# Transformer block with rotary attention heads, state-space groups and gated merge

A Trainium2 kernel in Tile, and a series of changes to it. Each change is traced through the code, then its result is given.

The kernel streams fp32 weights from DRAM, splits each block into a rounded `hi` and a remainder `lo`, and multiplies them on the tensor engine into four `mm` PSUM banks. Head and group streams issue the projections. Their slower side work (rotary, softmax, scan, decays, normalization) sits in generators held in the list `pending`. Each `project` call first takes two steps of the generator at the front of `pending`, so the Python order of these steps fixes which write stands before which read, and semaphores are derived from that order. The attention output `oT` and the state-space output `ym` are projected, gated, merged and projected once more, then normalized and stored row block by row block.

## The inputs

The reference program's inputs, by name, type and shape:

~~~text
x: float32 [1, 256, 2048]
positions: int32 [1, 256]
norm_w: float32 [1, 2048]
w_in: float32 [1, 2048, 24640]
conv_w: float32 [1, 4, 6144]
conv_b: float32 [1, 6144]
dt_bias: float32 [1, 64]
a_log: float32 [1, 64]
d_skip: float32 [1, 64]
ssd_norm_w: float32 [1, 4096]
w_attn_br: float32 [1, 1024, 2048]
w_ssd_br: float32 [1, 4096, 2048]
gate_b: float32 [1, 2, 2048]
w_out: float32 [1, 2048, 2048]
final_norm_w: float32 [2048]
~~~

## The kernel

This version passes the check below.

~~~python
import math
from contextlib import ExitStack
import numpy as np
import concourse.bacc as bacc
import concourse.bass as bass
import concourse.tile as tile
from concourse import mybir
from concourse.bass_utils import run_bass_kernel_spmd
from concourse.masks import make_identity
from concourse._compat import with_exitstack
F32 = mybir.dt.float32
FR = mybir.dt.float32r
BF = mybir.dt.bfloat16
I32 = mybir.dt.int32
AF = mybir.ActivationFunctionType
OP = mybir.AluOpType
PSUM = bass.MemoryType.PSUM
P = 128
S = 256
DM = 2048
KT = DM // P
HEADS = 8
NG = 3
HD = 128
GROUPS = 8
GH = 8
SSD_HEADS = GROUPS * GH
ROT = 32
CONV = 4
EPS = 1e-5
SCALE = HD ** -0.5
NEG = -1e30
C1 = 6.28125
C2 = 1.93500518798828125e-3
C3 = 3.0133989639580249786376953125e-07
C4 = 2.0 * math.pi - C1 - C2 - C3
ROUND = 12582912.0
PI_LOW = 3.1415925
HALF = 2048.0
WARM = 10
@with_exitstack
def block_kernel(ctx: ExitStack, tc: tile.TileContext, a: dict, out: bass.AP):
    nc = tc.nc
    act, dve, pe, sp, pool = nc.scalar, nc.vector, nc.tensor, nc.sync, nc.gpsimd
    consts = ctx.enter_context(tc.tile_pool(name="consts", bufs=1))
    big = ctx.enter_context(tc.tile_pool(name="big", bufs=1))
    wts = ctx.enter_context(tc.tile_pool(name="wts", bufs=2))
    work = ctx.enter_context(tc.tile_pool(name="work", bufs=1))
    psum = ctx.enter_context(tc.tile_pool(name="psum", bufs=1, space=PSUM))
    cs_dram = nc.dram_tensor("cs_rows", (SSD_HEADS, S), F32, kind="Internal").ap()
    def ps(name, cols, bufs):
        return psum.tile([P, cols], F32, name=name, bufs=bufs)
    def ps_main():
        return ps("mm", 512, 4)
    def ps_tp():
        return ps("tp", 512, 1)
    def ps_o():
        return ps("po", 512, 1)
    def ps_sc():
        return ps("sc", 512, 2)
    def w_tile(name, cols, bufs):
        return work.tile([P, cols], F32, name=name, bufs=bufs)
    def g1():
        return w_tile("g1", 256, 4)
    def s1():
        return w_tile("s1", 256, 3)
    def small(name, eng=pool):
        t = consts.tile(list(a[name].shape), F32, name=name + "_sb")
        eng.dma_start(t, a[name])
        return t
    def every_row(dst, name, eng=pool):
        src = a[name]
        eng.dma_start(dst, bass.AP(tensor=src.tensor, offset=src.offset, ap=[[0, dst.shape[0]], [1, src.shape[1]]]))
    pending = []
    def step(n=2):
        for _ in range(n):
            if pending:
                try:
                    next(pending[0])
                except StopIteration:
                    pending.pop(0)
    def flush():
        while pending:
            step()
    def weights(src, parts=1):
        cols = src.free_size()
        with tc.high_priority(offset=100000):
            raw = wts.tile([P, 1024], F32, name="raw", bufs=5)
            hi = wts.tile([P, 1024], FR, name="hi", bufs=4)
            lo = wts.tile([P, 1024], FR, name="lo", bufs=4)
            for i in range(parts):
                c = slice(i * cols // parts, (i + 1) * cols // parts)
                sp.dma_start(raw[:, c], src[:, c])
                act.copy(hi[:, c], raw[:, c])
                dve.tensor_sub(lo[:, c], raw[:, c], hi[:, c].bitcast(F32))
        return hi, lo
    def project(src, rhs, n=KT):
        step()
        pt = ps_main()
        for k in range(n):
            if k % 8 == 0:
                hi, lo = weights(src[:, k:k + 8].rearrange("p k c -> p (k c)"))
            w = slice(k % 8 * P, (k % 8 + 1) * P)
            pe.matmul(pt, hi[:, w], rhs[:, k].rearrange("p a t -> p (a t)"), start=k == 0, stop=False)
            pe.matmul(pt[:, :S], lo[:, w], rhs[:, k, 0], start=False, stop=k == n - 1)
        return pt
    NBK = 512
    def tokens(src, lhs, n=KT):
        po = [ps_main(), ps_main()]
        for kc in range(n // 2):
            if kc % 2 == 0:
                step()
            hi, lo = weights(src[kc])
            for k in range(2):
                kk = kc * 2 + k
                w = slice(k * NBK, (k + 1) * NBK)
                for t in range(2):
                    tk = slice(t * P, (t + 1) * P)
                    pe.matmul(po[t], lhs[:, kk, 0, tk], hi[:, w], start=kk == 0, stop=False)
                    pe.matmul(po[t], lhs[:, kk, 0, tk], lo[:, w], start=False, stop=False)
                    pe.matmul(po[t], lhs[:, kk, 1, tk], hi[:, w], start=False, stop=kk == n - 1)
        return po
    def evac(dst, pt, scale=1.0):
        tmp = g1()
        if scale != 1.0:
            act.mul(tmp, pt[:, S:], scale)
            dve.scalar_tensor_tensor(dst, pt[:, :S], scale, tmp, op0=OP.mult, op1=OP.add)
        else:
            act.copy(tmp, pt[:, S:])
            dve.tensor_add(dst, pt[:, :S], tmp)
    def silu_half(dst, half):
        th = g1()
        act.activation(th, half, AF.Tanh)
        dve.scalar_tensor_tensor(dst, th, 1.0, half, op0=OP.add, op1=OP.mult)
    def split(dst, src):
        act.copy(dst[:, 0], src)
        dve.tensor_sub(dst[:, 1], src, dst[:, 0].bitcast(F32))
    with tc.high_priority(offset=100000):
        nw = small("norm_w", sp)
    ones = consts.tile([P, P], F32, name="ones")
    dve.memset(ones, 1.0)
    with tc.high_priority(offset=100000):
        first = consts.tile([P, 1], F32, name="first")
        act.activation(first, ones[:, :1], AF.Copy)
    ident = consts.tile([P, P], F32, name="ident")
    make_identity(nc, ident)
    warm = ps_main()
    for _ in range(WARM):
        pe.matmul(warm[:, :P], ones, ones, start=True, stop=True)
    xs = big.tile([P, KT, 2, S], FR, name="xs")
    xw = big.tile([P, KT, S], F32, name="xw", tag="ysum")
    xsq = big.tile([P, KT, S], F32, name="xsq", tag="oT")
    xu = big.tile([P, KT, 2, S], FR, name="xu", tag="ym")
    def load_x(i):
        k = slice(2 * i, 2 * i + 2)
        with tc.high_priority(offset=100000):
            for part in ((slice(0, 1), slice(1, 2)) if i == 0 else (k,)):
                sp.dma_start(xw[:, part], a["xT"][:, part])
        act.activation(xsq[:, k], xw[:, k], AF.Square)
        if i:
            pool.tensor_add(xsq[:, 0:2], xsq[:, 0:2], xsq[:, k])
        with tc.high_priority(offset=100000):
            for part in ((slice(0, 1), slice(1, 2)) if i == 0 else (k,)):
                for kk in range(part.start, part.stop):
                    dve.tensor_scalar(xw[:, kk], xw[:, kk], nw[:, kk:kk + 1], None, op0=OP.mult)
                act.copy(xu[:, part, 0], xw[:, part])
                dve.tensor_sub(xu[:, part, 1], xw[:, part], xu[:, part, 0].bitcast(F32))
    def rsqrt_mean(dst, total, n, tmp, tmp2):
        dve.tensor_scalar(tmp, total, 1.0 / n, EPS, op0=OP.mult, op1=OP.add)
        act.activation(tmp2, tmp, AF.Sqrt)
        dve.reciprocal(dst, tmp2)
        dve.tensor_mul(tmp2, tmp, dst)
        dve.scalar_tensor_tensor(tmp2, tmp2, -0.5, dst, op0=OP.mult, op1=OP.mult)
        dve.scalar_tensor_tensor(dst, tmp2, 1.5, dst, op0=OP.add, op1=OP.mult)
    H = SSD_HEADS
    NV = NG * HD
    def apart(v):
        return v.rearrange("p (a h) -> p h a", h=2)
    def value_product(src, rhs, n, before=None):
        pv = [ps_main(), ps_main()]
        for kc in range(8):
            if before is not None:
                before(kc)
            hi, lo = weights(src[kc], 2 if before is not None and kc == 0 else 1)
            for k in range(2):
                kk = kc * 2 + k
                w = slice(k * n, (k + 1) * n)
                x_hi, x_lo = apart(rhs[:, kk, 0]), apart(rhs[:, kk, 1])
                for t in range(2):
                    pe.matmul(pv[t][:, :n], x_hi[:, t], hi[:, w], start=kk == 0, stop=False)
                    pe.matmul(pv[t][:, :n], x_hi[:, t], lo[:, w], start=False, stop=False)
                    pe.matmul(pv[t][:, :n], x_lo[:, t], hi[:, w], start=False, stop=kk == KT - 1)
        return pv
    def values(pv, scale=1.0):
        v = w_tile("v", 2 * NV, 1).rearrange("p (t c) -> p t c", t=2)
        for t in range(2):
            act.mul(v[:, t], pv[t][:, :NV], scale if isinstance(scale, float) else scale[t])
        return v
    tok = consts.tile([P, 5, H], F32, name="tok")
    dt_b = consts.tile([P, H], F32, name="dt_b")
    every_row(dt_b, "dt_bias")
    a_neg = small("a_log")
    pv0 = value_product(a["w_v0"], xu, NV + H, before=load_x)
    pool.tensor_add(xsq[:, 0], xsq[:, 0], xsq[:, 1])
    tot = ps_o()
    for t in range(2):
        pe.matmul(tot[:, t:t + 1], apart(xsq[:, 0])[:, t], ones[:, :1], start=True, stop=True)
    rcol = work.tile([P, 6], F32, name="rcol")
    rsqrt_mean(rcol[:, 0:2], tot[:, 0:2], DM, rcol[:, 2:4], rcol[:, 4:6])
    rstd = w_tile("prev", 512, 1)[:, :S]
    def rstd_rows():
        t = ps_tp()
        for i in range(2):
            pe.matmul(t[:, i * P:(i + 1) * P], rcol[:, i:i + 1].to_broadcast([P, P]), ident, start=True, stop=True)
        act.copy(apart(rstd), t[:, :S].rearrange("p (h a) -> p h a", h=2))
    def normalize():
        for _ in range(4):
            yield
        for i in range(4):
            k = slice(4 * i, 4 * i + 4)
            dve.tensor_mul(xw[:, k], xw[:, k], rstd[:, None, :].to_broadcast([P, 4, S]))
            act.copy(xs[:, k, 0], xw[:, k])
            dve.tensor_sub(xs[:, k, 1], xw[:, k], xs[:, k, 0].bitcast(F32))
            yield
    v0 = values(pv0, [rcol[:, 0:1], rcol[:, 1:2]])
    xv = w_tile("cb", S + P, 1)[:, :2 * H]
    for t in range(2):
        dve.scalar_tensor_tensor(xv[:, t * H:(t + 1) * H], pv0[t][:, NV:NV + H], rcol[:, t:t + 1], dt_b,
                                 op0=OP.mult, op1=OP.add)
    oT = big.tile([P, HEADS, 2, S], FR, name="oT", tag="oT")
    scratch = w_tile("four", 4 * S, 1)
    def step_sizes():
        e, r, s2, pol = (scratch[:, i * P:(i + 1) * P] for i in range(4))
        dve.scalar_tensor_tensor(e, xv, -1.0, xv, op0=OP.mult, op1=OP.max)
        act.activation(e, e, AF.Exp, scale=-1.0)
        dve.tensor_scalar(r, e, 2.0, None, op0=OP.add)
        dve.reciprocal(r, r)
        dve.tensor_mul(r, r, e)
        dve.tensor_mul(s2, r, r)
        dve.tensor_scalar(pol, s2, 2.0 / 15.0, None, op0=OP.mult)
        yield
        for n in (13, 11, 9, 7, 5, 3):
            dve.scalar_tensor_tensor(pol, pol, 2.0 / n, s2, op0=OP.add, op1=OP.mult)
        dve.scalar_tensor_tensor(pol, pol, 2.0, r, op0=OP.add, op1=OP.mult)
        dve.scalar_tensor_tensor(e, xv, 0.0, pol, op0=OP.max, op1=OP.add)
        act.activation(a_neg, a_neg, AF.Exp)
        dve.tensor_scalar(a_neg, a_neg, -1.0, None, op0=OP.mult)
        yield
    def decay_sums():
        e = scratch[:, :P]
        dp = ps_tp()
        for t in range(2):
            pe.transpose(dp[:H, t * P:(t + 1) * P], e[:, t * H:(t + 1) * H], ident)
        dt, cs, da = (scratch[:H, P + i * S:P + (i + 1) * S] for i in range(3))
        ex = scratch[:H, 7 * P:]
        act.copy(apart(dt), dp[:H, :S].rearrange("p (h a) -> p h a", h=2))
        yield
        dve.tensor_scalar(da, dt, a_neg, None, op0=OP.mult)
        for c in range(2):
            ch = slice(c * P, (c + 1) * P)
            dve.tensor_tensor_scan(cs[:, ch], ones[:H], da[:, ch], 0.0, op0=OP.mult, op1=OP.add)
        pool.dma_start(cs_dram, cs)
        dve.tensor_scalar(ex, cs[:, :P], -1.0, cs[:, P - 1:P], op0=OP.mult, op1=OP.add)
        yield
        yield
        yield
        t = ps_tp()
        for i, src in enumerate((dt[:, :P], dt[:, P:], cs[:, :P], cs[:, P:], ex)):
            pe.transpose(t[:, i * H:(i + 1) * H], src, ident[:H, :H])
        act.copy(tok, t[:, :5 * H].rearrange("p (i h) -> p i h", h=H))
        yield
    def room(name):
        return consts.tile(list(a[name].shape), F32, name=name + "_sb")
    freq, sign, tri, conv_w, conv_b, d_col, ssd_nw = late = [
        room(n) for n in ("inv_freq", "sign", "tri", "conv_w", "conv_b", "d_col", "ssd_norm_w")]
    mask = consts.tile([P, 2 * 512], BF, name="mask")
    def after_start(t):
        pool.tensor_copy(t, rcol[:t.shape[0], 0:1])
    def constants():
        mask_f = w_tile("cme", GH * P, 1)
        for t in (conv_w[:, 0, 0:1], conv_b[:, 0:1], mask_f[:, 0:1], freq):
            after_start(t)
        for t, n in zip(late, ("inv_freq", "sign", "tri", "conv_w", "conv_b", "d_col", "ssd_norm_w")):
            pool.dma_start(t, a[n])
        pool.dma_start(mask_f, a["mask"])
        yield
        act.mul(conv_w, conv_w, 0.5)
        act.mul(conv_b, conv_b, 0.5)
        act.copy(mask, mask_f)
        yield
    cosb = consts.tile([ROT, S], F32, name="cosb")
    sinb = consts.tile([ROT, S], F32, name="sinb")
    def angles():
        pi = work.tile([ROT, S], I32, name="pos_i", tag="za")
        every_row(pi, "pos")
        ang, n, nh = (s1()[:ROT] for _ in range(3))
        dve.tensor_scalar(ang, pi, freq, None, op0=OP.mult)
        dve.tensor_scalar(n, ang, 1.0 / (2.0 * math.pi), ROUND, op0=OP.mult, op1=OP.add)
        dve.tensor_scalar(n, n, ROUND, None, op0=OP.subtract)
        dve.tensor_scalar(nh, n, 1.0 / HALF, ROUND, op0=OP.mult, op1=OP.add)
        dve.tensor_scalar(nh, nh, ROUND, HALF, op0=OP.subtract, op1=OP.mult)
        dve.tensor_sub(n, n, nh)
        yield
        for c in (C1, C2, C3, C4):
            dve.scalar_tensor_tensor(ang, nh, -c, ang, op0=OP.mult, op1=OP.add)
            dve.scalar_tensor_tensor(ang, n, -c, ang, op0=OP.mult, op1=OP.add)
        dve.tensor_scalar(ang, ang, PI_LOW, -PI_LOW, op0=OP.min, op1=OP.max)
        act.activation(sinb, ang, AF.Sin)
        act.activation(cosb, ang, AF.Sin, scale=0.5)
        dve.tensor_scalar(sinb, sinb, sign, None, op0=OP.mult)
        dve.tensor_mul(cosb, cosb, cosb)
        dve.tensor_scalar(cosb, cosb, -2.0, 1.0, op0=OP.mult, op1=OP.add)
        yield
    sq_sum = consts.tile([P, S], F32, name="sq_sum")
    def ssd_stream(g):
        xbc = w_tile("six", 6 * S, 2).rearrange("p (i t) -> p i t", t=S)
        for i in range(6):
            ct = g * 4 + i if i < 4 else 32 + (i - 4) * GROUPS + g
            pt = project(a["w_xbc"][ct], xs)
            xc = work.tile([P, S + CONV - 1], F32, name="xc", bufs=2)
            dve.memset(xc[:, :CONV - 1], 0.0)
            evac(xc[:, CONV - 1:], pt)
            acc = g1()
            act.activation(acc, xc[:, CONV - 1:], AF.Identity, bias=conv_b[:, ct:ct + 1],
                           scale=conv_w[:, ct, CONV - 1:CONV])
            for j in range(CONV - 1):
                dve.scalar_tensor_tensor(acc, xc[:, j:j + S], conv_w[:, ct, j:j + 1], acc,
                                         op0=OP.mult, op1=OP.add)
            silu_half(xbc[:, i], acc)
        if g:
            flush()
        zs = w_tile("four", 4 * S, 1).rearrange("p (i t) -> p i t", t=S)
        for i in range(4):
            pt = project(a["w_z"][8 + g * 4 + i], xs)
            zh = g1()
            evac(zh, pt, scale=0.5)
            silu_half(zs[:, i], zh)
        return xbc, zs
    def ssd_side(g, xbc, zs):
        hs = slice(g * GH, (g + 1) * GH)
        b, c = xbc[:, 4], xbc[:, 5]
        csb = w_tile("eight", GH * S, 1).rearrange("p (j t) -> p j t", t=S)
        pool.dma_start(csb, bass.AP(tensor=cs_dram.tensor, offset=cs_dram.offset + g * GH * S,
                                    ap=[[0, P], [S, GH], [1, S]]))
        cb_ps = ps_o()
        pe.matmul(cb_ps[:, :S], b[:, :P], c, start=True, stop=True)
        pe.matmul(cb_ps[:, S:S + P], b[:, P:], c[:, P:], start=True, stop=True)
        cb = w_tile("cb", S + P, 1)
        dve.tensor_mul(cb[:, :P], cb_ps[:, :P], tri)
        dve.tensor_mul(cb[:, S:], cb_ps[:, S:S + P], tri)
        act.copy(cb[:, P:S], cb_ps[:, P:S])
        yield
        xdt = w_tile("xdt", 2 * 512, 1).rearrange("p (c f) -> p c f", c=2)
        m1 = w_tile("cme", GH * P, 1).rearrange("p (j l) -> p j l", l=P)
        def steps_in(ch):
            t = ps_tp()
            for i in range(4):
                pe.transpose(t[:, i * P:(i + 1) * P], xbc[:, i, ch * P:(ch + 1) * P], ident)
            dve.tensor_mul(xdt[:, ch].rearrange("p (j e) -> p j e", e=64), t.rearrange("p (j e) -> p j e", e=64),
                           tok[:, ch, hs, None].to_broadcast([P, GH, 64]))
        def decays(dst, src, col, lo):
            for j in range(GH):
                bias = tok[:, col, g * GH + j:g * GH + j + 1]
                if col == 4:
                    act.activation(dst[:, j], src[:, j], AF.Exp, bias=bias)
                else:
                    act.activation(dst[:, j], src[:, j], AF.Relu, bias=bias, scale=-1.0)
            if col != 4:
                act.activation(dst, dst, AF.Exp, scale=-1.0)
            dve.tensor_mul(dst, dst, cb[:, None, lo:lo + P].to_broadcast([P, GH, P]))
        steps_in(0)
        yield
        decays(m1, csb[:, :, P:], 3, S)
        yield
        steps_in(1)
        yield
        decays(csb[:, :, :P], csb[:, :, :P], 2, 0)
        yield
        decays(csb[:, :, P:], csb[:, :, P:], 4, P)
        yield
        for _ in range(2 if g else 4):
            yield
        for i in range(4):
            y = ps_o() if i % 2 else ps_sc()
            for ch in range(2):
                for h in range(2):
                    j = 2 * i + h
                    e = slice(j * 64, (j + 1) * 64)
                    rows = slice(h * 64, (h + 1) * 64)
                    if ch == 0:
                        pe.matmul(y[rows, :S], xdt[:, 0, e], csb[:, j], start=True, stop=False)
                    else:
                        pe.matmul(y[rows, P:S], xdt[:, 1, e], m1[:, j], start=False, stop=True)
            ct = g * 4 + i
            yz = s1()
            dve.scalar_tensor_tensor(yz, xbc[:, i], d_col[:, ct:ct + 1], y[:, :S], op0=OP.mult, op1=OP.add)
            dve.tensor_mul(yz, yz, zs[:, i])
            if ct == 0:
                act.activation(sq_sum, yz, AF.Square)
            else:
                q = s1()
                act.activation(q, yz, AF.Square)
                dve.tensor_add(sq_sum, sq_sum, q)
            dst = ym[:, ct % KT]
            act.mul(dst[:, 0], yz, ssd_nw[:, ct:ct + 1])
            dve.scalar_tensor_tensor(dst[:, 1], yz, ssd_nw[:, ct:ct + 1], dst[:, 0].bitcast(F32),
                                     op0=OP.mult, op1=OP.subtract)
            yield
    swap = [(i + ROT // 2) % ROT for i in range(ROT)]
    def head_stream(h):
        src = xs if h else xu
        qk = w_tile("six", 6 * S, 2).rearrange("p (i t) -> p i t", t=S)
        waiting = []
        for g in range(NG):
            for i, base in ((g, 0), (NG + g, NG * HEADS)):
                waiting.append((qk[:, i], project(a["w_qk"][base + g * HEADS + h], src)))
                if h == 0 and len(waiting) == 1 and i == 0:
                    continue
                if h == 0 and i == NG:
                    rstd_rows()
                for dst, pt in waiting:
                    dst = dst.rearrange("p (h a) -> p h a", h=2)
                    tmp = g1()
                    act.copy(tmp, pt[:, S:])
                    if h:
                        dve.tensor_add(dst, apart(pt[:, :S]), apart(tmp))
                    else:
                        dve.tensor_add(tmp, pt[:, :S], tmp)
                        dve.tensor_mul(dst, apart(tmp), apart(rstd))
                waiting = []
        flush()
        zh = g1()
        evac(zh, project(a["w_z"][h], src), scale=0.5)
        if h == 0:
            dve.tensor_mul(zh, zh, rstd)
        za = w_tile("za", S, 1)
        silu_half(za, zh)
        v = v0 if h == 0 else values(value_product(a["w_v"][h - 1], xs, NV))
        return qk, za, v
    def head_side(h, qk, za, v):
        both = w_tile("eight", GH * S, 1)
        sw = both[:ROT, :6 * S].rearrange("p (i t) -> p i t", t=S)
        rot = qk[:ROT]
        dve.stream_shuffle(sw, rot, swap)
        dve.tensor_mul(sw, sw, sinb[:, None, :].to_broadcast([ROT, 6, S]))
        dve.tensor_mul(rot, rot, cosb[:, None, :].to_broadcast([ROT, 6, S]))
        dve.tensor_add(rot, rot, sw)
        for _ in range(5 if h else 8):
            yield
        probs = w_tile("cme", 2 * 512, 1)
        pT = w_tile("xdt", 2 * 512, 1)
        o = ps_o()
        for t in range(2):
            tk = slice(t * P, (t + 1) * P)
            sc = ps_sc()
            pe.matmul(sc[:, :S], qk[:, 0, tk], qk[:, NG], start=True, stop=True)
            for g in (1, 2):
                pe.matmul(sc[:, (g + 1) * P:(g + 2) * P], qk[:, g, tk], qk[:, NG + g, tk], start=True, stop=True)
            p = probs[:, t * 512:(t + 1) * 512]
            st = work.tile([P, 4], F32, name="st", bufs=2)
            dve.tensor_tensor_reduce(p, sc, mask[:, t * 512:(t + 1) * 512], -SCALE, 3e38, op0=OP.add, op1=OP.min,
                                     accum_out=st[:, 0:1])
            act.activation(p, p, AF.Exp, bias=st[:, 0:1], scale=-1.0, accum_out=st[:, 1:2])
            dve.reciprocal(st[:, 2:3], st[:, 1:2])
            dve.tensor_scalar(p, p, st[:, 2:3], None, op0=OP.mult)
            yield
            yield
        for t in range(2):
            p = probs[:, t * 512:(t + 1) * 512]
            tp = ps_tp()
            for i in range(4):
                pe.transpose(tp[:, i * P:(i + 1) * P], p[:, i * P:(i + 1) * P], ident)
            pt = pT[:, t * 512:(t + 1) * 512]
            act.copy(pt, tp)
            yield
        yield
        for t in range(2):
            for i, (kt, g) in enumerate(((0, 0), (1, 0), (t, 1), (t, 2))):
                pe.matmul(o[:, t * P:(t + 1) * P], v[:, kt, g * HD:(g + 1) * HD],
                          pT[:, t * 512 + i * P:t * 512 + (i + 1) * P], start=i == 0, stop=i == 3)
        oz = s1()
        dve.tensor_mul(apart(oz), o[:, :S].rearrange("p (h a) -> p h a", h=2), apart(za))
        split(oT[:, h], oz)
        yield
    def ssd_project(half):
        for nb in range(4):
            po = tokens(a["w_ssd"][half, nb], ym)
            for t in range(2):
                dst = ysum[:, t, nb * NBK:(nb + 1) * NBK]
                if half:
                    dve.tensor_add(dst, dst, po[t])
                else:
                    act.copy(dst, po[t])
    def run_ssd(g):
        pending.append(ssd_side(g, *ssd_stream(g)))
    def run_head(h):
        pending.append(head_side(h, *head_stream(h)))
    pending += [normalize(), constants(), angles()]
    run_head(0)
    pending.append(step_sizes())
    run_head(1)
    pending.insert(0, decay_sums())
    ysum = big.tile([P, 2, DM], F32, name="ysum", tag="ysum")
    ym = big.tile([P, KT, 2, S], FR, name="ym", tag="ym")
    for g in range(4):
        run_ssd(g)
    for h in range(2, 4):
        run_head(h)
    ssd_project(0)
    flush()
    for g in range(4, 8):
        run_ssd(g)
    for h in range(4, 8):
        run_head(h)
    rs = consts.tile([P, 6], F32, name="rs")
    tot2 = ps_o()
    for t in range(2):
        pe.matmul(tot2[:, t:t + 1], sq_sum[:, t * P:(t + 1) * P], ones[:, :1], start=True, stop=True)
    rsqrt_mean(rs[:, 0:2], tot2[:, 0:2], 2 * DM, rs[:, 2:4], rs[:, 4:6])
    ssd_project(1)
    merged = big.tile([P, KT, 2, S], FR, name="merged", tag="ym")
    def merge_side(nb, th, pa):
        m = w_tile("xdt", 2 * NBK, 1).rearrange("p (t c) -> p t c", t=2)
        for t in range(2):
            ys = ysum[:, t, nb * NBK:(nb + 1) * NBK]
            dve.scalar_tensor_tensor(m[:, t], th[0][:, t], 1.0, pa[t], op0=OP.add, op1=OP.mult)
            dve.scalar_tensor_tensor(ys, th[1][:, t], 1.0, ys, op0=OP.add, op1=OP.mult)
            dve.scalar_tensor_tensor(m[:, t], ys, rs[:, t:t + 1], m[:, t], op0=OP.mult, op1=OP.add)
        yield
        yield
        for t in range(2):
            tp = ps_tp() if t else ps_o()
            for i in range(4):
                pe.transpose(tp[:, i * P:(i + 1) * P], m[:, t, i * P:(i + 1) * P], ident)
            tp = tp.rearrange("p (i c) -> p i c", i=4)
            hi, lo = (merged[:, nb * 4:nb * 4 + 4, j, t * P:(t + 1) * P] for j in range(2))
            act.mul(hi, tp, 0.5)
            dve.scalar_tensor_tensor(lo, tp, 0.5, hi.bitcast(F32), op0=OP.mult, op1=OP.subtract)
        yield
    for nb in range(4):
        gb = w_tile("cme", 2 * NBK, 1).rearrange("p (b c) -> p b c", b=2)
        src = a["gate_b"]
        pool.dma_start(gb, bass.AP(tensor=src.tensor, offset=src.offset + nb * NBK, ap=[[0, P], [DM, 2], [1, NBK]]))
        th = [w_tile(n, 2 * NBK, 2 if n == "six" else 1).rearrange("p (t c) -> p t c", t=2) for n in ("six", "four")]
        for br in range(2):
            po = tokens(a["w_gate"][br, nb], xs)
            for t in range(2):
                dve.tensor_add(th[br][:, t], po[t], gb[:, br])
                act.activation(th[br][:, t], th[br][:, t], AF.Tanh, scale=0.5)
        pa = tokens(a["w_attn"][nb], oT, HEADS)
        pending.append(merge_side(nb, th, pa))
    fw = w_tile("eight", DM, 1)
    every_row(fw, "final_norm_w")
    hres = big.tile([P, 2, DM], F32, name="hres", tag="ysum")
    ss = consts.tile([P, 2, 10], F32, name="ss")
    NB = 5
    edges = [0, 512, 1024, 1536, 1792, 2048]
    def out_block(nb, t, pt, xres):
        cols = slice(edges[nb], edges[nb + 1])
        n = cols.stop - cols.start
        dve.tensor_add(hres[:, t, cols], pt[:, :n], xres[:, t, :n])
        sqt = w_tile("prev", 512, 1)
        act.activation(sqt[:, :n], hres[:, t, cols], AF.Square, accum_out=ss[:, t, nb:nb + 1])
        dve.tensor_mul(hres[:, t, cols], hres[:, t, cols], fw[:, cols])
    def out_norm(t):
        rsqrt_mean(ss[:, t, 6:7], ss[:, t, 5:6], DM, ss[:, t, 7:8], ss[:, t, 8:9])
        for i in range(4):
            cols = slice(i * 512, (i + 1) * 512)
            if i % 2:
                act.mul(hres[:, t, cols], hres[:, t, cols], ss[:, t, 6:7])
            else:
                dve.tensor_scalar(hres[:, t, cols], hres[:, t, cols], ss[:, t, 6:7], None, op0=OP.mult)
            sp.dma_start(out[t * P:(t + 1) * P, cols], hres[:, t, cols])
    def residual(nb):
        n = edges[nb + 1] - edges[nb]
        xres = w_tile("cme", 4 * S, 1).rearrange("p (t c) -> p t c", t=2)
        pool.dma_start(xres[:, :, :n], a["x"].rearrange("(t p) d -> p t d", p=P)[:, :, edges[nb]:edges[nb + 1]])
        return xres
    for nb in range(NB - 1):
        n = edges[nb + 1] - edges[nb]
        xres = residual(nb)
        po = [ps_main(), ps_main()]
        per = 1024 // n
        for kk in range(KT):
            if nb == 0 and kk % 2 == 0:
                flush() if kk >= 10 else step()
            if kk % per == 0:
                hi, lo = weights(a[f"w_out{nb}"][kk // per])
            w = slice(kk % per * n, (kk % per + 1) * n)
            for t in range(2):
                tk = slice(t * P, (t + 1) * P)
                pe.matmul(po[t][:, :n], merged[:, kk, 0, tk], hi[:, w], start=kk == 0, stop=False)
                pe.matmul(po[t][:, :n], merged[:, kk, 0, tk], lo[:, w], start=False, stop=False)
                pe.matmul(po[t][:, :n], merged[:, kk, 1, tk], hi[:, w], start=False, stop=kk == KT - 1)
        for t in range(2):
            out_block(nb, t, po[t], xres)
    nb = NB - 1
    n = edges[nb + 1] - edges[nb]
    xres = residual(nb)
    wl = big.tile([P, 2, KT, n], FR, name="wl", tag="xs")
    for i in range(4):
        raw = wts.tile([P, 1024], F32, name="raw", bufs=5)
        sp.dma_start(raw, a[f"w_out{nb}"][i])
        k = slice(4 * i, 4 * i + 4)
        r3 = raw.rearrange("p (k c) -> p k c", k=4)
        act.copy(wl[:, 0, k], r3)
        dve.tensor_sub(wl[:, 1, k], r3, wl[:, 0, k].bitcast(F32))
    for t in range(2):
        tk = slice(t * P, (t + 1) * P)
        pt = ps_main()
        for kk in range(KT):
            pe.matmul(pt[:, :n], merged[:, kk, 0, tk], wl[:, 0, kk], start=kk == 0, stop=False)
            pe.matmul(pt[:, :n], merged[:, kk, 0, tk], wl[:, 1, kk], start=False, stop=False)
            pe.matmul(pt[:, :n], merged[:, kk, 1, tk], wl[:, 0, kk], start=False, stop=kk == KT - 1)
        out_block(nb, t, pt, xres)
        dve.tensor_reduce(ss[:, t, 5:6], ss[:, t, :NB], axis=mybir.AxisListType.X, op=OP.add)
        out_norm(t)
def layouts(x, positions, norm_w, w_in, conv_w, conv_b, dt_bias, a_log, d_skip, ssd_norm_w,
            w_attn_br, w_ssd_br, gate_b, w_out, final_norm_w):
    c = np.ascontiguousarray
    x, w = np.asarray(x)[0], np.asarray(w_in)[0]
    def blocks(cols):
        return c(cols.reshape(KT, P, -1, P).transpose(2, 1, 0, 3))
    def wide(cols):
        return c(cols.reshape(-1, 2, P, cols.shape[1] // 512, 512).transpose(3, 0, 2, 1, 4)
                 .reshape(cols.shape[1] // 512, -1, P, 1024))
    sizes = (3072, 3072, 3072, 1024, 4096, 6144, SSD_HEADS, 2 * DM)
    q0, k0, v0, za0, zs0, xbc0, dt0, g0 = np.cumsum((0,) + sizes[:-1]).tolist()
    wv = w[:, v0:za0].reshape(8, 2, P, NG, HEADS, HD).transpose(4, 0, 2, 1, 3, 5).reshape(HEADS, 8, P, 2, NG * HD)
    wdt = w[:, dt0:g0].reshape(8, 2, P, SSD_HEADS).transpose(0, 2, 1, 3)
    def per_channel(v):
        return c(np.asarray(v).reshape(-1, P).T)
    key = np.arange(P)
    order = np.arange(S).reshape(-1, 2).T.reshape(-1)
    def mask(half):
        t = order[half * P:(half + 1) * P]
        d = t[:, None] - order[None, :]
        e = t[:, None] - t[None, :]
        rows = [np.where((d >= 0) & (d <= 128), 0.0, NEG)]
        rows += [np.where((e >= 0) & (e % dil == 0), 0.0, NEG) for dil in (4, 16)]
        return np.concatenate(rows, 1).astype(np.float32)
    half = ROT // 2
    freq = (500000.0 ** (-np.arange(half) / half)).astype(np.float32)
    wo = np.asarray(w_out)[0]
    edges = [0, 512, 1024, 1536, 1792, 2048]
    blocks_out = {}
    for i in range(5):
        n = edges[i + 1] - edges[i]
        blocks_out[f"w_out{i}"] = c(wo[:, edges[i]:edges[i + 1]].reshape(-1, 1024 // n, P, n).transpose(0, 2, 1, 3)
                                    .reshape(-1, P, 1024))
    return {
        **blocks_out,
        "xT": c(x.T.reshape(KT, P, S).transpose(1, 0, 2)),
        "x": c(x),
        "pos": c(np.asarray(positions).reshape(1, S)[:, order]),
        "norm_w": per_channel(np.asarray(norm_w)[0]),
        "w_qk": blocks(w[:, q0:v0]),
        "w_v0": c(np.concatenate([wv[0], wdt], -1).reshape(8, P, -1)),
        "w_v": c(wv[1:].reshape(HEADS - 1, 8, P, -1)),
        "w_z": blocks(w[:, za0:xbc0]),
        "w_xbc": blocks(w[:, xbc0:dt0]),
        "w_gate": wide(w[:, g0:]).reshape(2, 4, 8, P, 1024),
        "conv_w": c(np.asarray(conv_w)[0].reshape(CONV, -1, P).transpose(2, 1, 0)),
        "conv_b": per_channel(np.asarray(conv_b)[0]),
        "dt_bias": np.asarray(dt_bias).reshape(1, -1),
        "a_log": np.asarray(a_log).reshape(-1, 1),
        "d_col": per_channel(np.repeat(np.asarray(d_skip)[0], 64)),
        "ssd_norm_w": per_channel(np.asarray(ssd_norm_w)[0]),
        "w_attn": wide(np.asarray(w_attn_br)[0]),
        "w_ssd": np.stack([wide(half) for half in np.asarray(w_ssd_br)[0].reshape(2, DM, DM)]),
        "gate_b": np.asarray(gate_b).reshape(1, 2 * DM),
        "final_norm_w": np.asarray(final_norm_w).reshape(1, DM),
        "tri": (key[None, :] >= key[:, None]).astype(np.float32),
        "mask": np.concatenate([mask(0), mask(1)], 1),
        "inv_freq": np.concatenate([freq, freq])[:, None].astype(np.float32),
        "sign": np.repeat(np.array([-1.0, 1.0], np.float32), half)[:, None],
    }
def build(arrays):
    nc = bacc.Bacc("TRN2", target_bir_lowering=False, num_devices=1)
    a = {n: nc.dram_tensor(n, v.shape, mybir.dt.from_np(v.dtype), kind="ExternalInput").ap()
         for n, v in arrays.items()}
    out = nc.dram_tensor("out", (S, DM), F32, kind="ExternalOutput").ap()
    with tile.TileContext(nc) as tc:
        block_kernel(tc, a, out)
    return nc
def kernel(**inputs):
    arrays = layouts(**inputs)
    nc = build(arrays)
    r = run_bass_kernel_spmd(nc, [arrays], core_ids=[0])
    return np.asarray(r.results[0]["out"]).reshape(1, S, DM)
~~~

## The check

Each version is built for the chip and then run in the instruction-level simulator with its race detector on. The run must end, and the outputs must be finite and agree with the reference within bounds. A version can fail by a data race (a PSUM bank conflict among them), a semaphore race, a deadlock, NaN or inf, wrong values, a read of memory that it has not written, or a refusal by the build. The simulator fills memory that was never written with NaN and refuses most reads of bytes that still belong to an earlier tile. Tile gives a tile its slot at its first write; tiles of one tag take their slots in the order in which the code first writes them, while other ready work may be reordered; a deadlock over slots is found when the kernel is built.

## Change 1, to the kernel above

~~~diff
--- before.py
+++ after.py
@@ -278,7 +278,9 @@
         pool.tensor_copy(t, rcol[:t.shape[0], 0:1])
     def constants():
         mask_f = w_tile("cme", GH * P, 1)
-        for t in (conv_w[:, 0, 0:1], conv_b[:, 0:1], mask_f[:, 0:1], freq):
+        after_start(a_neg)
+        pool.dma_start(a_neg, a["a_log"])
+        for t in (conv_w[:, 0, 0:1], mask_f[:, 0:1], *(t[:, 0:1] for t in late if t is not conv_w)):
             after_start(t)
         for t, n in zip(late, ("inv_freq", "sign", "tri", "conv_w", "conv_b", "d_col", "ssd_norm_w")):
             pool.dma_start(t, a[n])
~~~

Inside `constants` the change seeds `a_neg` from `rcol` and loads `a_log` into it a second time, and it extends the `after_start` seeding to every tile in `late`. Two things are to be checked: whether the reload of `a_neg` comes before `step_sizes` exponentiates it in place, and whether every column that `after_start` seeds is overwritten by its DMA before it is read.

`pending` starts as `[normalize(), constants(), angles()]`, and head 0's six `project` calls before `flush()` take two steps each. `normalize` uses steps 1 to 9: four empty yields, four blocks and its end. `constants` runs its first half on step 10, where `a_neg` is seeded from `rcol` and then loaded whole, 64 values, from `a["a_log"]`. Both writes follow the load by `small("a_log")` in code order on the same tile. `step_sizes` is appended only after `run_head(0)` returns, so `act.activation(a_neg, a_neg, AF.Exp)` reads the reloaded values, and no exponentiated value is overwritten.

`rcol` is complete before `run_head(0)`, so each seed copies written data. The seeds touch column 0 of `mask_f`, one column of `conv_w` and column 0 of the other six tiles in `late`. The `zip` loop then loads all seven tiles in full, and `pool.dma_start(mask_f, a["mask"])` covers all 1024 mask columns. The first reads, `act.mul(conv_w, conv_w, 0.5)` and its neighbours, stand after the `yield` on step 11; `angles` reads `freq` and `sign` later, in `flush()`. No seed reaches a reader.

Verdict: it passes the check.

Result: the version passed the check.

## Change 2, on top of change 1

~~~diff
--- before.py
+++ after.py
@@ -37,7 +37,7 @@
 ROUND = 12582912.0
 PI_LOW = 3.1415925
 HALF = 2048.0
-WARM = 10
+WARM = 16
 @with_exitstack
 def block_kernel(ctx: ExitStack, tc: tile.TileContext, a: dict, out: bass.AP):
     nc = tc.nc
@@ -97,12 +97,14 @@
     def project(src, rhs, n=KT):
         step()
         pt = ps_main()
-        for k in range(n):
+        for k in range(0, n, 2):
             if k % 8 == 0:
                 hi, lo = weights(src[:, k:k + 8].rearrange("p k c -> p (k c)"))
-            w = slice(k % 8 * P, (k % 8 + 1) * P)
-            pe.matmul(pt, hi[:, w], rhs[:, k].rearrange("p a t -> p (a t)"), start=k == 0, stop=False)
-            pe.matmul(pt[:, :S], lo[:, w], rhs[:, k, 0], start=False, stop=k == n - 1)
+            w = [slice((k + i) % 8 * P, ((k + i) % 8 + 1) * P) for i in range(2)]
+            for i in range(2):
+                pe.matmul(pt, hi[:, w[i]], rhs[:, k + i].rearrange("p a t -> p (a t)"), start=k + i == 0, stop=False)
+            for i in range(2):
+                pe.matmul(pt[:, :S], lo[:, w[i]], rhs[:, k + i, 0], start=False, stop=k + i == n - 1)
         return pt
     NBK = 512
     def tokens(src, lhs, n=KT):
@@ -149,16 +151,13 @@
         pe.matmul(warm[:, :P], ones, ones, start=True, stop=True)
     xs = big.tile([P, KT, 2, S], FR, name="xs")
     xw = big.tile([P, KT, S], F32, name="xw", tag="ysum")
-    xsq = big.tile([P, KT, S], F32, name="xsq", tag="oT")
+    xr = big.tile([P, 2, DM], F32, name="xr", tag="oT")
     xu = big.tile([P, KT, 2, S], FR, name="xu", tag="ym")
     def load_x(i):
         k = slice(2 * i, 2 * i + 2)
         with tc.high_priority(offset=100000):
             for part in ((slice(0, 1), slice(1, 2)) if i == 0 else (k,)):
                 sp.dma_start(xw[:, part], a["xT"][:, part])
-        act.activation(xsq[:, k], xw[:, k], AF.Square)
-        if i:
-            pool.tensor_add(xsq[:, 0:2], xsq[:, 0:2], xsq[:, k])
         with tc.high_priority(offset=100000):
             for part in ((slice(0, 1), slice(1, 2)) if i == 0 else (k,)):
                 for kk in range(part.start, part.stop):
@@ -191,22 +190,34 @@
                     pe.matmul(pv[t][:, :n], x_hi[:, t], lo[:, w], start=False, stop=False)
                     pe.matmul(pv[t][:, :n], x_lo[:, t], hi[:, w], start=False, stop=kk == KT - 1)
         return pv
-    def values(pv, scale=1.0):
+    def values(pv):
         v = w_tile("v", 2 * NV, 1).rearrange("p (t c) -> p t c", t=2)
         for t in range(2):
-            act.mul(v[:, t], pv[t][:, :NV], scale if isinstance(scale, float) else scale[t])
+            act.copy(v[:, t], pv[t][:, :NV])
         return v
     tok = consts.tile([P, 5, H], F32, name="tok")
     dt_b = consts.tile([P, H], F32, name="dt_b")
-    every_row(dt_b, "dt_bias")
-    a_neg = small("a_log")
+    a_neg = consts.tile([SSD_HEADS, 1], F32, name="a_neg")
     pv0 = value_product(a["w_v0"], xu, NV + H, before=load_x)
-    pool.tensor_add(xsq[:, 0], xsq[:, 0], xsq[:, 1])
-    tot = ps_o()
-    for t in range(2):
-        pe.matmul(tot[:, t:t + 1], apart(xsq[:, 0])[:, t], ones[:, :1], start=True, stop=True)
-    rcol = work.tile([P, 6], F32, name="rcol")
-    rsqrt_mean(rcol[:, 0:2], tot[:, 0:2], DM, rcol[:, 2:4], rcol[:, 4:6])
+    rcol = work.tile([P, 12], F32, name="rcol")
+    xv = w_tile("cb", S + P, 1)[:, :2 * H]
+    v0 = w_tile("v", 2 * NV, 1).rearrange("p (t c) -> p t c", t=2)
+    def statistics():
+        with tc.high_priority(offset=100000):
+            for t in range(2):
+                sp.dma_start(xr[:, t], a["x"].rearrange("(p h) d -> p h d", h=2)[:, t])
+        pool.tensor_copy(dt_b[:, 0:1], xu[:, 12, 1, 0:1].bitcast(F32))
+        every_row(dt_b, "dt_bias")
+        for t in range(2):
+            for i in range(2):
+                act.activation(w_tile("eight", DM // 2, 1), xr[:, t, i * 1024:(i + 1) * 1024], AF.Square,
+                               accum_out=rcol[:, 6 + 2 * i + t:7 + 2 * i + t])
+        dve.tensor_add(rcol[:, 10:12], rcol[:, 6:8], rcol[:, 8:10])
+        rsqrt_mean(rcol[:, 0:2], rcol[:, 10:12], DM, rcol[:, 2:4], rcol[:, 4:6])
+        for t in range(2):
+            act.mul(v0[:, t], pv0[t][:, :NV], rcol[:, t:t + 1])
+            dve.scalar_tensor_tensor(xv[:, t * H:(t + 1) * H], pv0[t][:, NV:NV + H], rcol[:, t:t + 1], dt_b,
+                                     op0=OP.mult, op1=OP.add)
     rstd = w_tile("prev", 512, 1)[:, :S]
     def rstd_rows():
         t = ps_tp()
@@ -222,12 +233,6 @@
             act.copy(xs[:, k, 0], xw[:, k])
             dve.tensor_sub(xs[:, k, 1], xw[:, k], xs[:, k, 0].bitcast(F32))
             yield
-    v0 = values(pv0, [rcol[:, 0:1], rcol[:, 1:2]])
-    xv = w_tile("cb", S + P, 1)[:, :2 * H]
-    for t in range(2):
-        dve.scalar_tensor_tensor(xv[:, t * H:(t + 1) * H], pv0[t][:, NV:NV + H], rcol[:, t:t + 1], dt_b,
-                                 op0=OP.mult, op1=OP.add)
-    oT = big.tile([P, HEADS, 2, S], FR, name="oT", tag="oT")
     scratch = w_tile("four", 4 * S, 1)
     def step_sizes():
         e, r, s2, pol = (scratch[:, i * P:(i + 1) * P] for i in range(4))
@@ -294,6 +299,7 @@
     sinb = consts.tile([ROT, S], F32, name="sinb")
     def angles():
         pi = work.tile([ROT, S], I32, name="pos_i", tag="za")
+        after_start(pi[:, 0:1])
         every_row(pi, "pos")
         ang, n, nh = (s1()[:ROT] for _ in range(3))
         dve.tensor_scalar(ang, pi, freq, None, op0=OP.mult)
@@ -416,7 +422,8 @@
         for g in range(NG):
             for i, base in ((g, 0), (NG + g, NG * HEADS)):
                 waiting.append((qk[:, i], project(a["w_qk"][base + g * HEADS + h], src)))
-                if h == 0 and len(waiting) == 1 and i == 0:
+                if h == 0 and i == 0:
+                    statistics()
                     continue
                 if h == 0 and i == NG:
                     rstd_rows()
@@ -498,7 +505,9 @@
     def run_head(h):
         pending.append(head_side(h, *head_stream(h)))
     pending += [normalize(), constants(), angles()]
-    run_head(0)
+    first_head = head_stream(0)
+    oT = big.tile([P, HEADS, 2, S], FR, name="oT", tag="oT")
+    pending.append(head_side(0, *first_head))
     pending.append(step_sizes())
     run_head(1)
     pending.insert(0, decay_sums())
~~~

The change computes the row statistics from `xr` in a new `statistics` function called after head 0's first projection, regroups `project`'s matmuls, and lengthens the warm-up. Two things are to be checked: whether `pv0`'s two `mm` banks, held until `statistics` reads them, leave `project` the banks it needs, and whether `xr` is last read before `oT`, of the same tag, is first written.

The `mm` tag has four buffers of one bank. They are first written by `warm`, `pv0[0]`, `pv0[1]` and head 0's first projection. `warm` has no reader, so its bank is free after 16 matmuls, and the second projection takes it. The third needs another bank. The readers that release `pv0`, `act.mul(v0[:, t], pv0[t][:, :NV], rcol[:, t:t + 1])` and the `xv` update, are issued by `statistics` before it. They wait on `xr`, `dt_b` and `rcol`, none of which needs a later matmul, so no circle forms. The regrouped `project` keeps one start, at `k + i == 0`, and its stop on the last `lo` product.

The last reads of `xr` are the four `AF.Square` passes in `statistics`, inside `head_stream(0)`. `oT` is first written by `split(oT[:, h], oz)` in `head_side`, queued only after `head_stream(0)` returns, so the shared slot changes hands after those reads.

The sums pair columns 6 with 8 and 7 with 9, both halves of one row. `rstd_rows` follows on projection two, ahead of `normalize`'s first block on step 5, and `constants` loads `a_neg` before `step_sizes`.

Verdict: it passes the check.

Result: the version passed the check.

## Change 3, on top of change 2

~~~diff
--- before.py
+++ after.py
@@ -202,11 +202,21 @@
     rcol = work.tile([P, 12], F32, name="rcol")
     xv = w_tile("cb", S + P, 1)[:, :2 * H]
     v0 = w_tile("v", 2 * NV, 1).rearrange("p (t c) -> p t c", t=2)
+    def room(name):
+        return consts.tile(list(a[name].shape), F32, name=name + "_sb")
+    freq, sign, tri, conv_w, conv_b, d_col, ssd_nw = late = [
+        room(n) for n in ("inv_freq", "sign", "tri", "conv_w", "conv_b", "d_col", "ssd_norm_w")]
+    pos_i = work.tile([ROT, S], I32, name="pos_i", tag="za")
     def statistics():
         with tc.high_priority(offset=100000):
             for t in range(2):
                 sp.dma_start(xr[:, t], a["x"].rearrange("(p h) d -> p h d", h=2)[:, t])
-        pool.tensor_copy(dt_b[:, 0:1], xu[:, 12, 1, 0:1].bitcast(F32))
+        for t, n in ((freq, "inv_freq"), (sign, "sign")):
+            pool.tensor_copy(t, xu[:ROT, 4, 1, 0:1].bitcast(F32))
+            pool.dma_start(t, a[n])
+        pool.tensor_copy(pos_i[:, 0:1], xu[:ROT, 4, 1, 0:1].bitcast(F32))
+        every_row(pos_i, "pos")
+        pool.tensor_copy(dt_b[:, 0:1], xu[:, 4, 1, 0:1].bitcast(F32))
         every_row(dt_b, "dt_bias")
         for t in range(2):
             for i in range(2):
@@ -225,8 +235,7 @@
             pe.matmul(t[:, i * P:(i + 1) * P], rcol[:, i:i + 1].to_broadcast([P, P]), ident, start=True, stop=True)
         act.copy(apart(rstd), t[:, :S].rearrange("p (h a) -> p h a", h=2))
     def normalize():
-        for _ in range(4):
-            yield
+        yield
         for i in range(4):
             k = slice(4 * i, 4 * i + 4)
             dve.tensor_mul(xw[:, k], xw[:, k], rstd[:, None, :].to_broadcast([P, 4, S]))
@@ -274,10 +283,6 @@
             pe.transpose(t[:, i * H:(i + 1) * H], src, ident[:H, :H])
         act.copy(tok, t[:, :5 * H].rearrange("p (i h) -> p i h", h=H))
         yield
-    def room(name):
-        return consts.tile(list(a[name].shape), F32, name=name + "_sb")
-    freq, sign, tri, conv_w, conv_b, d_col, ssd_nw = late = [
-        room(n) for n in ("inv_freq", "sign", "tri", "conv_w", "conv_b", "d_col", "ssd_norm_w")]
     mask = consts.tile([P, 2 * 512], BF, name="mask")
     def after_start(t):
         pool.tensor_copy(t, rcol[:t.shape[0], 0:1])
@@ -285,9 +290,9 @@
         mask_f = w_tile("cme", GH * P, 1)
         after_start(a_neg)
         pool.dma_start(a_neg, a["a_log"])
-        for t in (conv_w[:, 0, 0:1], mask_f[:, 0:1], *(t[:, 0:1] for t in late if t is not conv_w)):
+        for t in (conv_w[:, 0, 0:1], mask_f[:, 0:1], *(t[:, 0:1] for t in (tri, conv_b, d_col, ssd_nw))):
             after_start(t)
-        for t, n in zip(late, ("inv_freq", "sign", "tri", "conv_w", "conv_b", "d_col", "ssd_norm_w")):
+        for t, n in zip(late[2:], ("tri", "conv_w", "conv_b", "d_col", "ssd_norm_w")):
             pool.dma_start(t, a[n])
         pool.dma_start(mask_f, a["mask"])
         yield
@@ -298,11 +303,8 @@
     cosb = consts.tile([ROT, S], F32, name="cosb")
     sinb = consts.tile([ROT, S], F32, name="sinb")
     def angles():
-        pi = work.tile([ROT, S], I32, name="pos_i", tag="za")
-        after_start(pi[:, 0:1])
-        every_row(pi, "pos")
         ang, n, nh = (s1()[:ROT] for _ in range(3))
-        dve.tensor_scalar(ang, pi, freq, None, op0=OP.mult)
+        dve.tensor_scalar(ang, pos_i, freq, None, op0=OP.mult)
         dve.tensor_scalar(n, ang, 1.0 / (2.0 * math.pi), ROUND, op0=OP.mult, op1=OP.add)
         dve.tensor_scalar(n, n, ROUND, None, op0=OP.subtract)
         dve.tensor_scalar(nh, n, 1.0 / HALF, ROUND, op0=OP.mult, op1=OP.add)
@@ -504,7 +506,7 @@
         pending.append(ssd_side(g, *ssd_stream(g)))
     def run_head(h):
         pending.append(head_side(h, *head_stream(h)))
-    pending += [normalize(), constants(), angles()]
+    pending += [angles(), normalize(), constants()]
     first_head = head_stream(0)
     oT = big.tile([P, HEADS, 2, S], FR, name="oT", tag="oT")
     pending.append(head_side(0, *first_head))
~~~

The change moves the loads of `freq`, `sign` and `pos_i` into `statistics`, puts `angles` first in `pending`, and cuts `normalize`'s leading yields to one. Two things are to be checked: whether `rstd_rows` writes `rstd` before `normalize` first reads it, and whether `statistics` issues the writes of `pos_i` and `freq` before `angles` reads them.

`pending` now starts as `[angles(), normalize(), constants()]`, and each `project` takes two steps before its matmuls. `angles` keeps both of its yields, so it uses steps 1, 2 and, for its end, 3. Step 4, still inside the second projection, is `normalize`'s single leading yield. `rstd_rows()` is called after that projection, and `normalize` first multiplies by `rstd` on step 5, in the third. That order holds.

The writes of `freq`, `sign` and `pos_i` stand only in `statistics`, and `statistics()` is called when head 0's first `project` has returned. The `step()` at the top of that same `project` has by then already run step 1, whose first vector instruction is `dve.tensor_scalar(ang, pos_i, freq, None, op0=OP.mult)`.

So the read of `pos_i` is issued with no write ahead of it, and the later copy and DMA are ordered behind the read. `freq` is unwritten in the same instruction, and `sign` follows on step 2; `pos_i` is the instruction's first input operand. The rotary angles are taken from memory that nothing has filled.

Verdict: it reads memory that it has not written, or goes out of bounds.

Result: the version read memory that it had not written, or went out of bounds.

~~~text
RuntimeError: Attempt to read data for sbuf tensor pos_i_307 (id: 51) accessed memory that's uninitialized
~~~

## Change 4, on top of change 2

~~~diff
--- before.py
+++ after.py
@@ -202,10 +202,20 @@
     rcol = work.tile([P, 12], F32, name="rcol")
     xv = w_tile("cb", S + P, 1)[:, :2 * H]
     v0 = w_tile("v", 2 * NV, 1).rearrange("p (t c) -> p t c", t=2)
+    def room(name):
+        return consts.tile(list(a[name].shape), F32, name=name + "_sb")
+    freq, sign, tri, conv_w, conv_b, d_col, ssd_nw = late = [
+        room(n) for n in ("inv_freq", "sign", "tri", "conv_w", "conv_b", "d_col", "ssd_norm_w")]
+    pos_i = work.tile([ROT, S], I32, name="pos_i", tag="za")
     def statistics():
         with tc.high_priority(offset=100000):
             for t in range(2):
                 sp.dma_start(xr[:, t], a["x"].rearrange("(p h) d -> p h d", h=2)[:, t])
+        for t, n in ((freq, "inv_freq"), (sign, "sign")):
+            pool.tensor_copy(t, xu[:ROT, 12, 1, 0:1].bitcast(F32))
+            pool.dma_start(t, a[n])
+        pool.tensor_copy(pos_i[:, 0:1], xu[:ROT, 12, 1, 0:1].bitcast(F32))
+        every_row(pos_i, "pos")
         pool.tensor_copy(dt_b[:, 0:1], xu[:, 12, 1, 0:1].bitcast(F32))
         every_row(dt_b, "dt_bias")
         for t in range(2):
@@ -225,7 +235,7 @@
             pe.matmul(t[:, i * P:(i + 1) * P], rcol[:, i:i + 1].to_broadcast([P, P]), ident, start=True, stop=True)
         act.copy(apart(rstd), t[:, :S].rearrange("p (h a) -> p h a", h=2))
     def normalize():
-        for _ in range(4):
+        for _ in range(2):
             yield
         for i in range(4):
             k = slice(4 * i, 4 * i + 4)
@@ -274,10 +284,6 @@
             pe.transpose(t[:, i * H:(i + 1) * H], src, ident[:H, :H])
         act.copy(tok, t[:, :5 * H].rearrange("p (i h) -> p i h", h=H))
         yield
-    def room(name):
-        return consts.tile(list(a[name].shape), F32, name=name + "_sb")
-    freq, sign, tri, conv_w, conv_b, d_col, ssd_nw = late = [
-        room(n) for n in ("inv_freq", "sign", "tri", "conv_w", "conv_b", "d_col", "ssd_norm_w")]
     mask = consts.tile([P, 2 * 512], BF, name="mask")
     def after_start(t):
         pool.tensor_copy(t, rcol[:t.shape[0], 0:1])
@@ -285,9 +291,9 @@
         mask_f = w_tile("cme", GH * P, 1)
         after_start(a_neg)
         pool.dma_start(a_neg, a["a_log"])
-        for t in (conv_w[:, 0, 0:1], mask_f[:, 0:1], *(t[:, 0:1] for t in late if t is not conv_w)):
+        for t in (conv_w[:, 0, 0:1], mask_f[:, 0:1], *(t[:, 0:1] for t in (tri, conv_b, d_col, ssd_nw))):
             after_start(t)
-        for t, n in zip(late, ("inv_freq", "sign", "tri", "conv_w", "conv_b", "d_col", "ssd_norm_w")):
+        for t, n in zip(late[2:], ("tri", "conv_w", "conv_b", "d_col", "ssd_norm_w")):
             pool.dma_start(t, a[n])
         pool.dma_start(mask_f, a["mask"])
         yield
@@ -298,17 +304,13 @@
     cosb = consts.tile([ROT, S], F32, name="cosb")
     sinb = consts.tile([ROT, S], F32, name="sinb")
     def angles():
-        pi = work.tile([ROT, S], I32, name="pos_i", tag="za")
-        after_start(pi[:, 0:1])
-        every_row(pi, "pos")
         ang, n, nh = (s1()[:ROT] for _ in range(3))
-        dve.tensor_scalar(ang, pi, freq, None, op0=OP.mult)
+        dve.tensor_scalar(ang, pos_i, freq, None, op0=OP.mult)
         dve.tensor_scalar(n, ang, 1.0 / (2.0 * math.pi), ROUND, op0=OP.mult, op1=OP.add)
         dve.tensor_scalar(n, n, ROUND, None, op0=OP.subtract)
         dve.tensor_scalar(nh, n, 1.0 / HALF, ROUND, op0=OP.mult, op1=OP.add)
         dve.tensor_scalar(nh, nh, ROUND, HALF, op0=OP.subtract, op1=OP.mult)
         dve.tensor_sub(n, n, nh)
-        yield
         for c in (C1, C2, C3, C4):
             dve.scalar_tensor_tensor(ang, nh, -c, ang, op0=OP.mult, op1=OP.add)
             dve.scalar_tensor_tensor(ang, n, -c, ang, op0=OP.mult, op1=OP.add)
@@ -424,6 +426,7 @@
                 waiting.append((qk[:, i], project(a["w_qk"][base + g * HEADS + h], src)))
                 if h == 0 and i == 0:
                     statistics()
+                    pending.insert(0, angles())
                     continue
                 if h == 0 and i == NG:
                     rstd_rows()
@@ -504,7 +507,7 @@
         pending.append(ssd_side(g, *ssd_stream(g)))
     def run_head(h):
         pending.append(head_side(h, *head_stream(h)))
-    pending += [normalize(), constants(), angles()]
+    pending += [normalize(), constants()]
     first_head = head_stream(0)
     oT = big.tile([P, HEADS, 2, S], FR, name="oT", tag="oT")
     pending.append(head_side(0, *first_head))
~~~

The change loads `freq`, `sign` and `pos_i` in `statistics`, queues a single-yield `angles` at the front of `pending` after that call, and gives `normalize` two leading yields. Two things are to be checked: whether the steps taken before `rstd_rows` stop short of `normalize`'s first read of `rstd`, and whether `pos_i` and `freq` are written before `angles` reads them.

`pending` starts as `[normalize(), constants()]`, and every `project` takes two steps first. Head 0's first projection spends both on `normalize`'s two leading yields. `statistics()` then runs, and `pending.insert(0, angles())` puts `angles` in front. The second projection's steps are the whole body of `angles` and its end. `rstd_rows()` follows and writes `rstd`. Step 5, in the third projection, is the first to reach `dve.tensor_mul(xw[:, k], xw[:, k], rstd[:, None, :].to_broadcast([P, 4, S]))`, so the read stands behind the write. Steps 5 to 8 fill all four blocks of `xs`, which head 1 reads first.

`statistics` seeds and then loads `freq`, `sign` and all 256 columns of `pos_i` on 32 partitions. The seeds read `xu[:ROT, 12, 1, 0:1]`, written by `load_x(6)` during `value_product`. `angles` is created after that call, so its reads have these writes ahead of them.

`pos_i` shares tag `za` with the gate tile, which is first written after the six projections, once `angles` has read `pos_i`. `late[2:]` pairs its five tiles with five matching names in `constants`.

Verdict: it passes the check.

Result: the version passed the check.

## Change 5, to the kernel above

~~~diff
--- before.py
+++ after.py
@@ -214,7 +214,7 @@
             pe.matmul(t[:, i * P:(i + 1) * P], rcol[:, i:i + 1].to_broadcast([P, P]), ident, start=True, stop=True)
         act.copy(apart(rstd), t[:, :S].rearrange("p (h a) -> p h a", h=2))
     def normalize():
-        for _ in range(4):
+        for _ in range(2):
             yield
         for i in range(4):
             k = slice(4 * i, 4 * i + 4)
~~~

The change reduces the leading yields of `normalize` from four to two. Two things are to be checked: whether `rstd_rows` writes `rstd` before the step that runs `normalize`'s first multiplication by it, and whether all four blocks of `xs` are written before the first projection that reads `xs`.

Each `project` begins with `step()`, which takes two steps of `pending[0]`, here `normalize()`. Head 0's first projection consumes the two leading yields. The loop then hits `continue`, because `waiting` holds one entry and `i == 0`. The second projection, `i == NG`, calls `step()` before its matmuls, and step 3 resumes `normalize` inside its block loop with `dve.tensor_mul(xw[:, k], xw[:, k], rstd[:, None, :].to_broadcast([P, 4, S]))`. Step 4 does the same for block 1.

The only writer of `rstd`, a slice of the `prev` tile, is `act.copy(apart(rstd), ...)` in `rstd_rows`, and `rstd_rows()` is called after that second `project` returns. The two multiplications are therefore issued with no write of `rstd` ahead of them, and the copy is ordered behind their reads. `rcol` is finished by then, but it is not what they read.

The four blocks of `xs` are issued on steps 3 to 6, and head 0 projects from `xu`, so the first reader of `xs` is head 1. That order holds, yet blocks 0 and 1 of `xw` and `xs` are scaled by memory that nothing has filled.

Verdict: it reads memory that it has not written, or goes out of bounds.

Result: the version read memory that it had not written, or went out of bounds.

~~~text
RuntimeError: Attempt to read data for sbuf tensor prev_319 (id: 42) accessed memory that's uninitialized
~~~
